# First chunk of the gated-delta recurrence: state products, residue, output accumulation and the semaphore counts around them

A Trainium2 kernel in raw Bass, reviewed for correctness before it was run.

## The reference

~~~python
import math
import jax, jax.numpy as jnp
from jax import lax
import numpy as np
D_MODEL = 1024
BATCH = 1
SEQ = 1024
DEPTH = 2
CHUNK = 64
N_META = 16
N_A_LAYERS = DEPTH // 2
N_B_LAYERS = DEPTH - N_A_LAYERS
GDN_HEADS = 8
GDN_HEAD_DIM = 128
GDN_WIDTH = GDN_HEADS * GDN_HEAD_DIM
CONV_WIDTH = 4
SB_HEADS = 16
SB_HEAD_DIM = 64
SB_WIDTH = SB_HEADS * SB_HEAD_DIM
SB_BLOCK = 128
D_FF = -(-(8 * D_MODEL) // (3 * 256)) * 256
GDN_IN_COLS = 4 * GDN_WIDTH + 2 * GDN_HEADS
EPS = 1e-6
kernel_name = "yoco_gdn_stickbreaking_hybrid"
def rms_norm(x, g):
    xf = x.astype(jnp.float32)
    y = xf * lax.rsqrt(jnp.mean(xf * xf, axis=-1, keepdims=True) + EPS)
    return (y * g.astype(jnp.float32)).astype(x.dtype)
def l2_normalize(x):
    return x * lax.rsqrt(jnp.sum(x * x, axis=-1, keepdims=True) + EPS)
def causal_depthwise_conv(x, w):
    L = x.shape[1]
    xp = jnp.pad(x, ((0, 0), (CONV_WIDTH - 1, 0), (0, 0)))
    return sum(xp[:, i:i + L] * w[i] for i in range(CONV_WIDTH))
def gated_delta_chunked(q, k, v, g, beta):
    b, nh, L, dk = q.shape
    dv = v.shape[-1]
    n = L // CHUNK
    q = q.reshape(b, nh, n, CHUNK, dk) * (dk ** -0.5)
    k = k.reshape(b, nh, n, CHUNK, dk)
    v = v.reshape(b, nh, n, CHUNK, dv)
    g = g.reshape(b, nh, n, CHUNK)
    beta = beta.reshape(b, nh, n, CHUNK)
    G = jnp.cumsum(g, axis=-1)
    incl = jnp.tril(jnp.ones((CHUNK, CHUNK), dtype=bool))
    strict = jnp.tril(jnp.ones((CHUNK, CHUNK), dtype=bool), -1)
    diff = G[..., :, None] - G[..., None, :]
    decay = jnp.where(incl, jnp.exp(jnp.where(incl, diff, 0.0)), 0.0)
    kk = jnp.einsum('bhnid,bhnjd->bhnij', k, k)
    lower = jnp.eye(CHUNK, dtype=q.dtype) + jnp.where(strict, beta[..., :, None] * decay * kk, 0.0)
    rhs = jnp.concatenate([beta[..., None] * v, (beta * jnp.exp(G))[..., None] * k], axis=-1)
    sol = lax.linalg.triangular_solve(lower, rhs, left_side=True, lower=True, unit_diagonal=True)
    u_base = sol[..., :dv]
    w_corr = sol[..., dv:]
    attn = jnp.einsum('bhnid,bhnjd->bhnij', q, k) * decay
    q_dec = q * jnp.exp(G)[..., None]
    g_last = G[..., -1]
    k_dec = k * jnp.exp(g_last[..., None] - G)[..., None]
    def step(S, inp):
        u_b, w_c, a_c, qd, kd, gl = inp
        u = u_b - jnp.einsum('bhcd,bhde->bhce', w_c, S)
        o = jnp.einsum('bhcd,bhde->bhce', qd, S) + jnp.einsum('bhij,bhje->bhie', a_c, u)
        S = S * jnp.exp(gl)[..., None, None] + jnp.einsum('bhcd,bhce->bhde', kd, u)
        return S, o
    xs = tuple(jnp.moveaxis(t, 2, 0) for t in (u_base, w_corr, attn, q_dec, k_dec, g_last))
    S0 = jnp.zeros((b, nh, dk, dv), dtype=q.dtype)
    _, o = lax.scan(step, S0, xs)
    return jnp.moveaxis(o, 0, 2).reshape(b, nh, L, dv)
def gdn_mixer(h, w_in, conv_w, a_log, dt_bias, onorm_g, w_out):
    b, L, _ = h.shape
    proj = h @ w_in
    qkv = jax.nn.silu(causal_depthwise_conv(proj[..., :3 * GDN_WIDTH], conv_w)).astype(jnp.float32)
    gate = proj[..., 3 * GDN_WIDTH:4 * GDN_WIDTH].astype(jnp.float32)
    a_in = proj[..., 4 * GDN_WIDTH:4 * GDN_WIDTH + GDN_HEADS].astype(jnp.float32)
    b_in = proj[..., 4 * GDN_WIDTH + GDN_HEADS:].astype(jnp.float32)
    heads = lambda t: t.reshape(b, L, GDN_HEADS, GDN_HEAD_DIM).transpose(0, 2, 1, 3)
    q = l2_normalize(heads(qkv[..., :GDN_WIDTH]))
    k = l2_normalize(heads(qkv[..., GDN_WIDTH:2 * GDN_WIDTH]))
    v = heads(qkv[..., 2 * GDN_WIDTH:])
    g = (-jnp.exp(a_log.astype(jnp.float32)) * jax.nn.softplus(a_in + dt_bias.astype(jnp.float32))).transpose(0, 2, 1)
    beta = jax.nn.sigmoid(b_in).transpose(0, 2, 1)
    front = (-N_META) % CHUNK
    back = (-(front + L)) % CHUNK
    p4 = ((0, 0), (0, 0), (front, back), (0, 0))
    p3 = ((0, 0), (0, 0), (front, back))
    o = gated_delta_chunked(jnp.pad(q, p4), jnp.pad(k, p4), jnp.pad(v, p4), jnp.pad(g, p3), jnp.pad(beta, p3))
    o = o[:, :, front:front + L].transpose(0, 2, 1, 3)
    o = o * lax.rsqrt(jnp.mean(o * o, axis=-1, keepdims=True) + EPS) * onorm_g.astype(jnp.float32)
    o = o * jax.nn.silu(gate.reshape(b, L, GDN_HEADS, GDN_HEAD_DIM))
    return o.reshape(b, L, GDN_WIDTH).astype(h.dtype) @ w_out
def shared_kv(h, norm_g, w_kv):
    b, L, _ = h.shape
    kv = (rms_norm(h, norm_g) @ w_kv).astype(jnp.float32).reshape(b, L, 2, SB_HEADS, SB_HEAD_DIM)
    return kv[:, :, 0].transpose(0, 2, 1, 3), kv[:, :, 1].transpose(0, 2, 1, 3)
def sb_mixer(h, k_sh, v_sh, w_q, w_o):
    b, L, _ = h.shape
    q = (h @ w_q).astype(jnp.float32).reshape(b, L, SB_HEADS, SB_HEAD_DIM).transpose(0, 2, 1, 3)
    pad = (-L) % SB_BLOCK
    Lp = L + pad
    p4 = ((0, 0), (0, 0), (0, pad), (0, 0))
    q, k, v = jnp.pad(q, p4), jnp.pad(k_sh, p4), jnp.pad(v_sh, p4)
    nb = Lp // SB_BLOCK
    q_blocks = q.reshape(b, SB_HEADS, nb, SB_BLOCK, SB_HEAD_DIM).transpose(2, 0, 1, 3, 4)
    key_pos = jnp.arange(Lp)
    scale = SB_HEAD_DIM ** -0.5
    def one_block(args):
        q_blk, blk = args
        q_pos = blk * SB_BLOCK + jnp.arange(SB_BLOCK)
        visible = key_pos[None, :] < q_pos[:, None]
        z = jnp.einsum('bhqd,bhkd->bhqk', q_blk, k) * scale
        log_beta = jax.nn.log_sigmoid(z)
        log_keep = jnp.where(visible, log_beta - z, 0.0)
        log_w = log_beta + lax.cumsum(log_keep, axis=3, reverse=True) - log_keep
        w = jnp.where(visible, jnp.exp(log_w), 0.0)
        return jnp.einsum('bhqk,bhkd->bhqd', w, v)
    o = lax.map(one_block, (q_blocks, jnp.arange(nb)))
    o = o.transpose(1, 2, 0, 3, 4).reshape(b, SB_HEADS, Lp, SB_HEAD_DIM)[:, :, :L]
    o = o.transpose(0, 2, 1, 3).reshape(b, L, SB_WIDTH).astype(h.dtype)
    return o @ w_o
def swiglu(h, w_gate_up, w_down):
    gu = h @ w_gate_up
    return (jax.nn.silu(gu[..., :D_FF]) * gu[..., D_FF:]) @ w_down
def setup_inputs(seed: int = 0) -> dict:
    key = jax.random.key(seed)
    ks = jax.random.split(key, 20)
    f32 = jnp.float32
    dense = lambda k, shape, fan_in: jax.random.normal(k, shape, f32) * (fan_in ** -0.5)
    gain = lambda k, shape: 1.0 + 0.02 * jax.random.normal(k, shape, f32)
    dt = jnp.exp(jax.random.uniform(ks[5], (N_A_LAYERS, GDN_HEADS), f32, math.log(1e-3), math.log(1e-1)))
    return {
        "x": jax.random.normal(ks[0], (BATCH, SEQ, D_MODEL), f32),
        "meta_tokens": jax.random.normal(ks[1], (N_META, D_MODEL), f32),
        "gdn_norm_g": gain(ks[2], (N_A_LAYERS, D_MODEL)),
        "gdn_w_in": dense(ks[3], (N_A_LAYERS, D_MODEL, GDN_IN_COLS), D_MODEL),
        "gdn_conv_w": dense(ks[4], (N_A_LAYERS, CONV_WIDTH, 3 * GDN_WIDTH), CONV_WIDTH),
        "gdn_a_log": jnp.log(jax.random.uniform(ks[6], (N_A_LAYERS, GDN_HEADS), f32, 1.0, 16.0)),
        "gdn_dt_bias": dt + jnp.log(-jnp.expm1(-dt)),
        "gdn_onorm_g": gain(ks[7], (N_A_LAYERS, GDN_HEAD_DIM)),
        "gdn_w_out": dense(ks[8], (N_A_LAYERS, GDN_WIDTH, D_MODEL), GDN_WIDTH),
        "kv_norm_g": gain(ks[9], (D_MODEL,)),
        "w_kv": dense(ks[10], (D_MODEL, 2 * SB_WIDTH), D_MODEL),
        "sb_norm_g": gain(ks[11], (N_B_LAYERS, D_MODEL)),
        "sb_w_q": dense(ks[12], (N_B_LAYERS, D_MODEL, SB_WIDTH), D_MODEL),
        "sb_w_o": dense(ks[13], (N_B_LAYERS, SB_WIDTH, D_MODEL), SB_WIDTH),
        "ffn_norm_g": gain(ks[14], (DEPTH, D_MODEL)),
        "ffn_w_gate_up": dense(ks[15], (DEPTH, D_MODEL, 2 * D_FF), D_MODEL),
        "ffn_w_down": dense(ks[16], (DEPTH, D_FF, D_MODEL), D_FF),
        "final_norm_g": gain(ks[17], (D_MODEL,)),
    }
def reference(x, meta_tokens, gdn_norm_g, gdn_w_in, gdn_conv_w, gdn_a_log, gdn_dt_bias,
              gdn_onorm_g, gdn_w_out, kv_norm_g, w_kv, sb_norm_g, sb_w_q, sb_w_o,
              ffn_norm_g, ffn_w_gate_up, ffn_w_down, final_norm_g):
    b = x.shape[0]
    meta = jnp.broadcast_to(meta_tokens.astype(x.dtype)[None], (b, N_META, D_MODEL))
    h = jnp.concatenate([meta, x], axis=1)
    k_sh = None
    v_sh = None
    for layer in range(DEPTH):
        if layer < N_A_LAYERS:
            h = h + gdn_mixer(rms_norm(h, gdn_norm_g[layer]), gdn_w_in[layer], gdn_conv_w[layer],
                              gdn_a_log[layer], gdn_dt_bias[layer], gdn_onorm_g[layer], gdn_w_out[layer])
        else:
            j = layer - N_A_LAYERS
            h = h + sb_mixer(rms_norm(h, sb_norm_g[j]), k_sh, v_sh, sb_w_q[j], sb_w_o[j])
        h = h + swiglu(rms_norm(h, ffn_norm_g[layer]), ffn_w_gate_up[layer], ffn_w_down[layer])
        if layer == N_A_LAYERS - 1:
            k_sh, v_sh = shared_kv(h, kv_norm_g, w_kv)
    return rms_norm(h, final_norm_g)[:, N_META:]
_drawn_inputs = setup_inputs
def setup_inputs(seed=0):
    import zlib
    import numpy as np
    out = dict(_drawn_inputs(seed))
    spreads = {}
    factors = {'gdn_onorm_g': 4.438,
     'kv_norm_g': 5.395,
     'sb_norm_g': 8.0,
     'ffn_norm_g': 3.021,
     'final_norm_g': 2.872}
    for name, (base, spread) in spreads.items():
        noise = np.random.default_rng([zlib.crc32(name.encode()), seed]).standard_normal(out[name].shape)
        drawn = base * np.exp(spread * noise) if base else spread * noise
        out[name] = __import__('jax').numpy.asarray(drawn.astype(out[name].dtype))
    for name, factor in factors.items():
        out[name] = (out[name] * factor).astype(out[name].dtype)
    return out
~~~

## The kernel before

This version passed the check below.

Parts that the change does not touch are left out, as marked.

~~~python
import concourse.bass as bass
from concourse import mybir
from contextlib import ExitStack
F32 = mybir.dt.float32
F32R = mybir.dt.float32r
BF16 = mybir.dt.bfloat16
ALU = mybir.AluOpType
ACT = mybir.ActivationFunctionType
D = 1024
KT = D // 128
SEQ = 1024
META = 16
L = SEQ + META
GH, GD = 8, 128
FF = 2816
EPS = 1e-6
C = 104
NC = L // C
HG = 4
GW = HG * C
LEVELS = 7
BELOW = [(2, 4, 26, 2), (4, 8, 13, 4), (8, 16, 6, 8), (16, 32, 3, 16), (32, 40, 2, 32)]
WIDTH = [52, 52, 48, 48, 64]
TXW = 2 * C + 256
NEG = -1e30
LOG_EXP = "natural_log_exp_and_others"
QB = SEQ // 128
PAIRS = 8
ALL_CH = [(0, 348), (348, 346), (694, 346)]
SEQ_CH = [(META, 512), (META + 512, 512)]
SEQ_NCH = [(META + 256 * i, 256) for i in range(4)]
FG = FF // 256
# ... lines 33 to 42 left out
P_IN = Phase(32, 4, ALL_CH, None)
P_GO = Phase(8, 4, ALL_CH, P_IN)
P_KV = Phase(16, 4, ALL_CH, P_GO)
P_Q = Phase(8, 4, SEQ_CH, P_KV)
P_O = Phase(8, 4, SEQ_CH, P_Q)
TAKEN0 = {P_IN: 6, P_GO: 102, P_KV: 126, P_Q: 174, P_O: 190}
SMALL = 15
OUT_BANK = [0, 2, 0, 2, 4, 6, 0, 2]
# ... lines 51 to 54 left out
CONSTS = 3 + sum(3 if w > 1 << v else 1 for v in range(LEVELS) for _, _, w in level_blocks(1 << v))
UNITS = [(h, i) for big in (7, 6, 5, 4) for h in range(2) for i in (big, 7 - big)]
NU = len(UNITS)
TURNS = [[(0, 1)], [(0, 2)], [(0, 3)], [(0, 3), (3, 1)], [(0, 4), (4, 1)], [(0, 4), (4, 2)], [(0, 4), (4, 3)],
         [(0, 3), (3, 3), (6, 2)]]
V_PARTS = [(0, 4), (4, 4), (8, 1)]
V_SLOT = {9: 0, 10: 1, 11: 2}
# ... lines 62 to 75 left out
TURN_NO = turn_numbers()
# ... lines 77 to 82 left out
X_OF = [0, 4, 1, 2, 5, 3, 6]
GP = 2 * FG
DOWN_K = [(0, 4), (4, 4), (8, 3)]
NP = GP + 4 * len(DOWN_K)
RING = (4, 5)
STEPS = [(p, i) for i in (0, 2, 6, 1, 3, 4, 5) for p in range(2)] + [(p, i) for p in range(2, GP) for i in range(7)]
# ... lines 89 to 91 left out
STEP_NO = {s: n for n, s in enumerate(STEPS)}
RAW_DONE = [max(STEP_NO[p, i] for i in range(7) if i != 5) for p in range(NP)]
REFILL_ORDER = [0, 1, 2, 3, 4, 6, 5]
BLOCKS = [(0, 0), (1, 0), (1, 1), (0, 1)]
KEPT = {0: 0, 1: 1, 6: 2, 3: 3, 2: 4, 4: 5, 5: 6}
# ... lines 97 to 102 left out
ADDS = [(p, i, w, r) for p, i in STEPS for w, r in adds(p, i)]
READ_FROM = [max([e + 1 for e in range(a) if ADDS[e][0] == v[0] and ADDS[e][2] == v[3]], default=0) for a, v in enumerate(ADDS)]
FIRST_ADD = {s: min([a for a, v in enumerate(ADDS) if v[:2] == s], default=None) for s in STEPS}
READ_OUT = [max([a + 1 for a, v in enumerate(ADDS) if STEP_NO[v[:2]] <= n], default=0) for n in range(len(STEPS))]
COMPLETE = {(p, b): max(a + 1 for a, v in enumerate(ADDS) if v[0] == p and v[2] == b) for p in range(NP) for b in BLOCKS}
COMPLETE_STEP = {(p, b): max(STEP_NO[v[:2]] for v in ADDS if v[0] == p and v[2] == b) for p in range(NP) for b in BLOCKS}
GATE_STEP = {k: 8 if k == (0, (0, 0)) else COMPLETE_STEP[k] for k in COMPLETE_STEP if k[0] < GP and k[0] % 2 == 0}
FINISH_AT = {}
# ... lines 111 to 117 left out
SUM_AT = {}
# ... lines 119 to 124 left out
SUM_NO = {s: n for n, s in enumerate([(0, 5), (0, 3), (1, 5), (1, 3), (0, 1), (1, 1), (0, 6), (1, 6)]
                                     + [s for n in sorted(SUM_AT) for s in SUM_AT[n]])}
INTO_NO = {s: n for n, s in enumerate([s for n in sorted(FINISH_AT) for s in FINISH_AT[n] if s[0] >= GP])}
TILE_ORDER = [0, 1, 2, 3, 4, 5, 7, 6]
# ... lines 129 to 140 left out
Y_AT = {len(STEPS) - 5: [0, 1], len(STEPS) - 3: [2, 3], len(STEPS) - 2: [4, 5]}
REFILL_AT = {STEP_NO[GP + 4 * c, 0] + (-3, -1, 1, 2, 4, 5, 7)[o]: (c, i) for c in range(len(DOWN_K)) for o, i in enumerate(REFILL_ORDER)}
def trunk(nc, x, meta_tokens, gdn_norm_g, gdn_w_in, gdn_conv_w, gdn_a_log, gdn_dt_bias, gdn_onorm_g,
# ... lines 144 to 146 left out
    s_in = nc.dram_tensor("s_in", (NC, 128, 32 * C), F32).ap()
    s_kh = nc.dram_tensor("s_kh", (8, 128, L), F32).ap()
    s_kl = nc.dram_tensor("s_kl", (8, 128, L), F32).ap()
    s_dv = nc.dram_tensor("s_dv", (8, 128, L), F32).ap()
    s_g = nc.dram_tensor("s_g", (NC, 8, C), F32).ap()
    s_a = [nc.dram_tensor(f"s_a{i}", (FG, 7, 128, n // 2), F32).ap() for i, n in ((0, L), (1, SEQ))]
    s_qh = nc.dram_tensor("s_qh", (8, 128, SEQ), F32).ap()
    s_ql = nc.dram_tensor("s_ql", (8, 128, SEQ), F32).ap()
# ... lines 155 to 164 left out
    with ctx:
        def sem(name):
            return ctx.enter_context(nc.semaphore(name))
        def keep(name, shape, dt=F32):
            return ctx.enter_context(nc.sbuf_tensor(name, shape, dt))
# ... lines 170 to 174 left out
        CONV, GN, ON, KVN, SBN, FN, FIN = 0, 96, 104, 105, 113, 121, 137
# ... lines 176 to 220 left out
        for m in mills:
            with ExitStack() as a:
                def ff(name, shape, dt=F32):
                    return a.enter_context(nc.sbuf_tensor(f"{name}_{m.layer}", shape, dt))
                def operand(q):
                    with ExitStack() as b:
                        m.QP[q] = b.enter_context(nc.sbuf_tensor(f"QP{q}_{m.layer}", [128, 4, 2, m.hn], F32R))
                    with ExitStack() as b:
                        m.QF[q] = b.enter_context(nc.sbuf_tensor(f"QF{q}_{m.layer}", [128, 4, 2, m.hn], F32))
                    ff(f"q_space{q}", [128, 8 * m.hn])
                if m.layer:
                    with ExitStack() as b:
                        gB1 = b.enter_context(nc.sbuf_tensor("gB1", [128, D], F32))
                        fo1 = b.enter_context(nc.sbuf_tensor("fo1", [128, 4, D], F32))
                        fsq1 = b.enter_context(nc.sbuf_tensor("fsq1", [128, 8], F32))
# ... lines 236 to 241 left out
                with ExitStack() as b:
                    m.QL3 = b.enter_context(nc.sbuf_tensor(f"QL3_{m.layer}", [128, 4, m.hn], F32R))
# ... lines 244 to 258 left out
                if m.layer:
                    m.sums = [m.sg[:, 0, 1, :], m.sg[:, 1, 1, :]]
                    m.sum_of = m.sums
                    with ExitStack() as b:
                        m.square = b.enter_context(nc.sbuf_tensor("sqt1", [128, m.hn], F32))
# ... lines 264 to 270 left out
        with ExitStack() as a:
            a.enter_context(nc.sbuf_tensor("y_pad", [128, 19168], F32))
            YB = a.enter_context(nc.sbuf_tensor("YB", [128, 2, 2, L], F32R))
            kraw, kWL, kWH = [None] * 4, [None] * 4, [None] * 4
            def kv_slot(s):
                with ExitStack() as b:
                    kraw[s] = b.enter_context(nc.sbuf_tensor(f"kraw{s}", [128, D], F32))
                kWL[s] = a.enter_context(nc.sbuf_tensor(f"kWL{s}", [128, D], F32R))
                kWH[s] = a.enter_context(nc.sbuf_tensor(f"kWH{s}", [128, D], F32R))
            kv_slot(0)
            kv_slot(1)
            a.enter_context(nc.sbuf_tensor("k_pad", [128, 64], F32))
            YA = a.enter_context(nc.sbuf_tensor("YA", [128, 6, 2, L], F32R))
# ... lines 284 to 289 left out
        with ExitStack() as a:
            def over_x(name, shape, dt=F32):
                return a.enter_context(nc.sbuf_tensor(name, shape, dt))
            with ExitStack() as b:
                xin = b.enter_context(nc.sbuf_tensor("xin", [128, 9, D], F32))
                prow = b.enter_context(nc.sbuf_tensor("prow", [128, 128], F32))
                prow2 = b.enter_context(nc.sbuf_tensor("prow2", [24, 128], F32))
                sqx = b.enter_context(nc.sbuf_tensor("sqx", [128, D], F32))
            with ExitStack() as b:
                b.enter_context(nc.sbuf_tensor("xpad", [128, KT, L], F32))
                obuf = b.enter_context(nc.sbuf_tensor("obuf", [128, 2, L], F32))
                with ExitStack() as e:
                    cin = e.enter_context(nc.sbuf_tensor("cin", [128, L + 3], F32))
                lastH = b.enter_context(nc.sbuf_tensor("lastH", [128, D], F32R))
                b.enter_context(nc.sbuf_tensor("cin_pad", [128, L + 3 - D], F32))
                cac = b.enter_context(nc.sbuf_tensor("cac", [128, L], F32))
                rsA = b.enter_context(nc.sbuf_tensor("rsA", [128, L], F32))
                with ExitStack() as e:
                    abT = e.enter_context(nc.sbuf_tensor("abT", [128, L], F32))
                lastL = b.enter_context(nc.sbuf_tensor("lastL", [128, D], F32R))
                b.enter_context(nc.sbuf_tensor("abT_pad", [128, L - D], F32))
                alog = b.enter_context(nc.sbuf_tensor("alog", [C, 8], F32))
                dtb = b.enter_context(nc.sbuf_tensor("dtb", [C, 8], F32))
                t80 = [b.enter_context(nc.sbuf_tensor(f"t80_{i}", [C, NC, 8], F32)) for i in range(3)]
                gts = b.enter_context(nc.sbuf_tensor("gts", [C, NC, 8], F32))
                gT = b.enter_context(nc.sbuf_tensor("gT", [8 * NC, C], F32))
            with ExitStack() as b:
                raw45 = [b.enter_context(nc.sbuf_tensor(f"raw{s}", [128, D], F32)) for s in (4, 5)]
# ... lines 318 to 321 left out
            AH = over_x("AH", [128, 2, L], F32R)
            AL = over_x("AL", [128, 2, L], F32R)
            with ExitStack() as b:
                b.enter_context(nc.sbuf_tensor("sqb_pad", [128, 64], F32))
                sqb = b.enter_context(nc.sbuf_tensor("sqb", [128, 2, KT, 348], F32))
        with ExitStack() as a:
            def att_x(name, shape, dt=F32):
                return a.enter_context(nc.sbuf_tensor(name, shape, dt))
# ... lines 330 to 339 left out
        with ExitStack() as a:
            def head_only(name, shape):
                return a.enter_context(nc.sbuf_tensor(name, shape, F32))
# ... lines 343 to 345 left out
            EG = [head_only(f"EG{g}", [128, GW]) for g in range(2)]
            sq = [head_only(f"sq{g}", [128, 2, GW]) for g in range(2)]
            rr = head_only("rr", [128, 2, GW])
            KQ = [head_only(f"KQ{g}", [128, HG, 2, C]) for g in range(2)]
            onx = head_only("onx", [128, KT, L])
        XH = keep("XH", [128, KT, L], F32R)
        XL = keep("XL", [128, KT, L], F32R)
        with ExitStack() as a:
            rs = a.enter_context(nc.sbuf_tensor("rs", [128, L], F32))
            sqa = a.enter_context(nc.sbuf_tensor("sqa", [128, L], F32))
            sqt = a.enter_context(nc.sbuf_tensor("sqt", [128, 512], F32))
        with ExitStack() as a:
            def gdn_const(name, shape, dt=F32):
                return a.enter_context(nc.sbuf_tensor(name, shape, dt))
# ... lines 360 to 371 left out
        with ExitStack() as a:
            def att(name, shape, dt=F32):
                return a.enter_context(nc.sbuf_tensor(name, shape, dt))
# ... lines 375 to 380 left out
            PB = [att("PB0", [128, 1152]), None]
# ... lines 382 to 395 left out
        with ExitStack() as a:
            def core(name, shape, dt=F32):
                return a.enter_context(nc.sbuf_tensor(name, shape, dt))
# ... lines 399 to 407 left out
            LT = pair("LT", [C, 5 * 256 + 160])
# ... lines 409 to 417 left out
            M = pair("M", [C, GW])
            TX = pair("TX", [128, TXW])
            X5 = pair("X5", [C, 256])
            MB = pair("MB", [C, 256])
            Ru = pair("Ru", [C, 512])
            S = pair("S", [128, 512])
# ... lines 424 to 427 left out
        with ExitStack() as a:
            raw = [a.enter_context(nc.sbuf_tensor(f"raw{s}", [128, D], F32)) for s in range(4)] + raw45
        WL = [keep(f"WL{s}", [128, D], F32R) for s in range(4)] + WL45
        WH = [keep(f"WH{s}", [128, D], F32R) for s in range(4)] + WH45
        raw, WL, WH = raw + kraw, WL + kWL, WH + kWH
        raw, WL, WH = raw + raw[3:4], WL + [lastL], WH + [lastH]
        YH = keep("YH", [128, KT, L], F32R)
        YL = keep("YL", [128, KT, L], F32R)
        PS = ctx.enter_context(nc.psum_tensor("PS", [128, 8, 512], F32))
# ... lines 437 to 456 left out
        SQ_END, R_END = 43, 7
# ... lines 458 to 472 left out
        def upper(t, v):
# ... lines 474 to 476 left out
            return t[..., 0:2 * b * count].rearrange(("p (m w) -> p m w" if len(t.shape) == 2 else "p h (m w) -> p h m w"),
                                                     w=2 * b)[..., 0:b]
        def split(t, v):
            return t.rearrange(("p (m w) -> p m w" if len(t.shape) == 2 else "p h (m w) -> p h m w"), w=BELOW[v][3])
        def since(ended, n):
            return ended[0], ended[1] + n
        spare = iter([(cs[n][g], NC) for n in "ss kk tr ft ks up op oss us r sq m0 eg vt kn dm nt att kd uf".split() for g in range(2)]
                     + [(cs[n][g], 6 * NC) for n in "x xu xc u lt".split() for g in range(2)]
                     + [(cs[n][g], 2 * NC) for n in "qk rn dec oc orn on".split() for g in range(2)]
                     + [(cs[n][g], NC - 1) for n in "sp sm2 snew".split() for g in range(2)])
        for m in mills:
            (m.f_sum, m.f_hi, m.f_lo, m.f_mm, m.f_t, m.f_d, m.f_s, m.f_g, m.f_r, m.f_a, m.f_x, m.f_h, m.q_a, m.q_b, m.q_c, m.q_lo,
             m.q_t, m.q_p, m.q_g, m.d_hi, m.d_lo, m.st_a, m.st_b, m.st_c, m.st_d) = (next(spare) for _ in range(25))
# ... lines 490 to 509 left out
        PARTS = [2] * 8 + [1] * 8 + [2] * 8
# ... lines 511 to 529 left out
        TILES = [(0, META, 8)] + [(META + 128 * t, 128, t) for t in range(8)]
        IN_JOBS = [(h, s) for h in range(GH) for s in range(3)] + [(h, 3) for h in range(GH)]
        QKV = 3 * GH
        LAST = len(IN_JOBS) - 1
        LAST_BANK = [3, 1, 3]
        LAST_SLOT = 10
        GO_ORDER = [(0, 0), (1, 0), (0, 1), (1, 1), (2, 0), (2, 1), (3, 0), (3, 1), (0, 2), (1, 2), (2, 2), (3, 2)] + [(l, ch) for l in range(4, 8) for ch in range(3)]
        GO_BANK = [6, 7, 2, 3, 0, 1, 6, 7, 4, 5] + [i % 6 for i in range(8, 10)] + [i % 6 for i in range(12, 24)]
        GO_PREV = [max([v for v in range(i) if GO_BANK[v] == GO_BANK[i]], default=-1) for i in range(24)]
        PLACE = {P_GO: {lc: i for i, lc in enumerate(GO_ORDER)},
                 P_O: {(l, ch): 2 * l + ch for l in range(8) for ch in range(2)}}
        X_GROUP = [0, 0, 1, 1, 2, 2, 2, 3, 3]
        ON_POOL = (2, 4, 6, 8)
        OPENED = {(0, 0): 1, (1, 0): 2, (0, 1): 3, (1, 1): 4, (0, 2): 5, (1, 2): 6}
        Y_NEED = [(3, 1), (4, 3), (5, 4)]
        @block.sync
        def _(sp):
# ... lines 547 to 584 left out
            for c in range(1, NC):
                for g in range(2):
                    sp.wait_ge(cs["eg"][g], c)
                    sp.wait_ge(cs["dm"][g], c)
                sp.dma_start(gBc[:, :, :], s_g[c:c + 1].broadcast_to([128, 8, C])).then_inc(c_gb, 16)
                for g in range(2):
                    sp.wait_ge(cs["kn"][g], c)
                    sp.wait_ge(cs["sq"][g], c)
                sp.dma_start(Xqk[:, :, :], s_in[c, :, 0:16 * C].rearrange("p (t j) -> p t j", j=C)).then_inc(c_load, 16)
                for g in range(2):
                    sp.wait_ge(cs["tr"][g], c)
                sp.dma_start(Xv[:, :, :], s_in[c, :, 16 * C:24 * C].rearrange("p (t j) -> p t j", j=C)).then_inc(c_loadv, 16)
                if c > 1:
                    gate_load(c - 2)
            gate_load(NC - 2)
            for g in range(2):
                sp.wait_ge(cs["up"][g], NC - 1)
                sp.wait_ge(cs["r"][g], NC - 1)
                sp.wait_ge(cs["att"][g], NC)
                sp.wait_ge(cs["op"][g], NC - 1)
                sp.wait_ge(cs["sp"][g], NC - 1)
                sp.wait_ge(cs["ks"][g], NC - 1)
                sp.wait_ge(cs["lt"][g], 6 * (NC - 1))
            def weight(ph, l):
                s = 6 + l % 4 if ph in (P_KV, P_Q) else l % 4
# ... lines 610 to 680 left out
            def load_pair(j):
                KL, KH, QS = keys_of(j)
# ... lines 683 to 727 left out
        def _(pool):
# ... lines 729 to 769 left out
            def squares(h, g):
                pool.wait_ge(c_load, 16 * (h + 1))
                if h:
                    pool.wait_ge(cs["ss"][g], h)
                src = Xqk[:, :, :].rearrange("p (w h) j -> p w h j", w=2)[:, :, HG * g:HG * g + HG, :]
                pool.tensor_tensor(sq[g][:, :, :].rearrange("p w (h j) -> p w h j", h=HG), src, src,
                                   ALU.mult).then_inc(cs["sq"][g], 1)
            def keep_in(j):
                h, s = IN_JOBS[j]
# ... lines 779 to 786 left out
            def mask(c, k, g):
                if k == 1:
                    pool.wait_ge(cs["nt"][g], c + 1)
                    if c == 0:
                        pool.wait_ge(lt0, g + 1)
# ... lines 792 to 804 left out
            def first_mask(h, g):
                pool.wait_ge(cs["nt"][g], h + 1)
                if h > 1:
                    pool.wait_ge(cs["up"][g], h - 1)
                pool.tensor_tensor(by_head(U[h % 2][g][:, :]), by_head(NT[h % 2][g][:, :]),
                                   lvl[:, 0, :].unsqueeze(1).broadcast_to([C, HG, C]), ALU.mult).then_inc(cs["m0"][g], 1)
            def decayed(h, g, w):
                dst = (Kde, Qd)[w][h % 2][g]
                pool.wait_ge(cs["kn"][g], h + 1)
                pool.wait_ge(cs["eg"][g], h + 1)
                if h > 1:
                    pool.wait_ge(cs[("ks", "op")[w]][g], h - 1)
                pool.tensor_tensor(by_head(dst[:, :]), KQ[g][:, :, w, :], by_head(EG[g][:, :]), ALU.mult).then_inc(cs["qk"][g], 1)
            def fade(t, g):
                pool.wait_ge(cs["op"][g], t + 1)
                pool.wait_ge(cs["eg"][g], t + 1)
                if t:
                    pool.wait_ge(cs["snew"][g], t)
                else:
                    pool.wait_ge(c_s0, 6)
                pool.tensor_tensor(by_head(S[g][:, :]), by_head(S[g][:, :]),
                                   egl[:, t % 3, HG * g:HG * g + HG].unsqueeze(2).broadcast_to([128, HG, 128]),
                                   ALU.mult).then_inc(cs["sm2"][g], 1)
            for c in range(-1, NC + 1):
                levels, t, h = 0 <= c < NC, c - 1, c + 1
# ... lines 830 to 863 left out
                if c == -1:
                    pool.wait_ge(mm_chunk, P_GO.mm0)
                    for g in range(2):
                        pool.memset(MB[g][:, :], 0.0).then_inc(c_s0, 1)
                    decayed(0, 0, 0)
                if head:
# ... lines 870 to 872 left out
                if c == -1:
                    for g in range(2):
                        pool.memset(S[g][:, :], 0.0).then_inc(c_s0, 1)
                        pool.memset(X5[g][0:64, :], 0.0).then_inc(c_s0, 1)
            t0, n = ALL_CH[1]
            for g in range(2):
# ... lines 879 to 981 left out
        def _(act):
# ... lines 983 to 1039 left out
            def norms(h, g):
                act.wait_ge(cs["ss"][g], h + 1)
                if g or h:
                    act.wait_ge(cs["kn"][1 - g], h + g)
# ... lines 1044 to 1073 left out
            def decays(h, g):
# ... lines 1075 to 1077 left out
                if h > 2:
                    act.wait_ge(cs["sm2"][g], h - 2)
                act.activation(by_head(EG[g][:, :]), gBc[:, HG * g:HG * g + HG, :], ACT.Exp)
                act.activation(egl[:, h % 3, HG * g:HG * g + HG].unsqueeze(2), gBc[:, HG * g:HG * g + HG, C - 1:C],
                               ACT.Exp).then_inc(cs["eg"][g], 1)
            def masked(h, g):
                act.wait_ge(cs["dm"][g], h + 1)
                act.activation(kdx[g][:, :], kdx[g][:, :], ACT.Exp).then_inc(cs["dec"][g], 1)
                if h:
                    act.activation(dec[g][:, :], dec[g][:, :], ACT.Exp).then_inc(cs["dec"][g], 1)
            def values(h, g):
                act.wait_ge(cs["tr"][g], h + 1)
                if h > 1:
                    act.wait_ge(cs["r"][g], h - 1)
                act.activation(V[h % 2][g][:, :], PS[0:C, 7, :], ACT.Copy).then_inc(cs["vt"][g], 1)
            def copy_x(c, v, g):
                act.wait_ge(cs["x"][g], 6 * c + v + 1)
                if v < 5:
                    act.activation(TX[g][:, :], PS[:, 2 * g, 0:TXW], ACT.Copy).then_inc(cs["xc"][g], 1)
                else:
                    if c == 0:
                        act.wait_ge(c_s0, 6)
                    x4 = X5[g][64:C, :].rearrange("p (q h a) -> p q h a", q=2, h=2)
                    act.activation(x4[:, :, 0, :], PS[64:C, 2 * g, 0:128].rearrange("p (q a) -> p q a", q=2), ACT.Copy)
# ... lines 1102 to 1109 left out
            def result(t, g):
                act.wait_ge(cs["op"][g], t + 1)
                if t:
                    act.wait_ge(cs["oss"][g], t)
                    act.wait_ge(cs["on"][g], 2 * t)
                act.activation(osq[g][:, :], PS[:, 4 + g, 0:GW], ACT.Square).then_inc(cs["oc"][g], 1)
                act.activation(o[g][:, :], PS[:, 4 + g, 0:GW], ACT.Copy).then_inc(cs["oc"][g], 1)
            def result_norm(t, g):
                act.wait_ge(cs["oss"][g], t + 1)
                if t:
                    act.wait_ge(cs["on"][g], 2 * t)
# ... lines 1121 to 1123 left out
            def high(ch, g):
                t0, n = ALL_CH[ch]
                if ch == 0:
                    act.wait_ge(cs["qk"][g], 2 * NC)
                    act.wait_ge(cs["tr"][g], NC)
                act.wait_ge(cs["on"][0], 2 * (-(-(t0 + n) // C)))
                act.wait_ge(cs["on"][1], 2 * (-(-(t0 + n) // C)))
# ... lines 1131 to 1412 left out
        def _(dve):
# ... lines 1414 to 1500 left out
            def first_differences(h, g):
                dve.wait_ge(c_gb, 16 * (h + 1))
                if h:
                    dve.wait_ge(cs["att"][g], h)
                    dve.wait_ge(cs["kd"][g], h)
                for i in range(HG):
                    y = dve.scalar_tensor_tensor(dec[g][:, i * C:(i + 1) * C], gBc[0:C, HG * g + i, :],
# ... lines 1508 to 1510 left out
            def unit(h, g):
                dve.wait_ge(cs["rn"][g], 2 * h + 2)
                dve.wait_ge(c_load, 16 * (h + 1))
                if h:
                    dve.wait_ge(cs["tr"][g], h)
                    dve.wait_ge(cs["qk"][g], 2 * h)
                dve.tensor_tensor(KQ[g][:, :, 0, :], Xqk[:, 8 + HG * g:8 + HG * g + HG, :], by_head(rr[:, 1, :]), ALU.mult)
# ... lines 1518 to 1564 left out
            def differences(h, g):
                if h:
                    first_differences(h, g)
                dve.tensor_tensor(kdx[g][:, :].unsqueeze(2), gBc[0:C, HG * g:HG * g + HG, C - 1:C],
                                  sm[:, h, HG * g:HG * g + HG].unsqueeze(2), ALU.subtract).then_inc(cs["dm"][g], 1)
            def scores(h, g):
                b0, p = (4 if g else 6), h % 2
                dve.wait_ge(cs["kk"][g], h + 1)
                dve.wait_ge(cs["dec"][g], 2 * h + 2 if h else 1)
                if h > 1:
                    dve.wait_ge(cs["lt"][g], 6 * (h - 1))
                    dve.wait_ge(cs["m0"][g], h - 1)
                    dve.wait_ge(cs["op"][g], h - 1)
                for i in range(HG):
                    y = dve.scalar_tensor_tensor(NT[p][g][:, i * C:(i + 1) * C], PS[0:C, b0 + i // 2, 2 * C * (i % 2):2 * C * (i % 2) + C],
                                                 sm[:, h, 8 + HG * g + i:9 + HG * g + i], dec[g][:, i * C:(i + 1) * C],
                                                 ALU.mult, ALU.mult)
                y.then_inc(cs["nt"][g], 1)
                dve.tensor_tensor(attn[p][g][:, :].rearrange("p (b h j) -> p b h j", b=2, h=2),
                                  PS[0:C, b0:b0 + 2, 0:GW].rearrange("p b (h w j) -> p b h w j", h=2, w=2)[:, :, :, 1, :],
                                  dec[g][:, :].rearrange("p (b h j) -> p b h j", b=2, h=2), ALU.mult).then_inc(cs["att"][g], 1)
            def keys(h, g):
                dve.wait_ge(cs["tr"][g], h + 1)
                dve.wait_ge(cs["dec"][g], 2 * h + 1 if h else 2)
                if h > 1:
                    dve.wait_ge(cs["sp"][g], h - 1)
                dve.tensor_tensor(by_head(Kd[h % 2][g][:, :]), by_head(PS[0:C, 6, :]),
                                  kdx[g][:, :].unsqueeze(2).broadcast_to([C, HG, 128]), ALU.mult).then_inc(cs["kd"][g], 1)
            def first_m(h, g):
                dve.wait_ge(cs["ft"][g], h + 1)
                if h == 0:
                    dve.wait_ge(c_s0, 2)
                ps3 = by_head(PS[0:C, 2 * g + 1, 0:GW])
                dve.tensor_tensor(split(by_head(MB[g][:, :])[:, :, 0:52], 0), lower(ps3, 0),
# ... lines 1599 to 1601 left out
            def add_u(c, v, g):
# ... lines 1603 to 1613 left out
                else:
                    dst = by_head(U[c % 2][g][0:64, :])[:, :, 64:C]
                    dve.tensor_tensor(dst, by_head(PS[0:64, 2 * g, 0:160]), dst, ALU.add).then_inc(cs["uf"][g], 1)
            def residue(t, g):
                dve.wait_ge(cs["ks"][g], t + 1)
                dve.wait_ge(cs["vt"][g], t + 1)
                if t:
                    dve.wait_ge(cs["sp"][g], t)
                dve.tensor_tensor(Ru[g][:, :], V[t % 2][g][:, :], PS[0:C, 4 + g, :], ALU.subtract).then_inc(cs["r"][g], 1)
            def updates(t, g):
                dve.wait_ge(cs["up"][g], t + 1)
                dve.tensor_tensor(by_head(Ru[g][:, :]), by_head(PS[0:C, 4 + g, :]),
                                  sm[:, t, 16 + HG * g:16 + HG * g + HG].unsqueeze(2).broadcast_to([C, HG, 128]),
                                  ALU.mult).then_inc(cs["us"][g], 1)
            def state(t, g):
                dve.wait_ge(cs["sp"][g], t + 1)
                dve.wait_ge(cs["sm2"][g], t + 1)
                dve.tensor_tensor(S[g][:, :], PS[:, 6 + g, :], S[g][:, :], ALU.add).then_inc(cs["snew"][g], 1)
            def gated(t, g):
                dve.wait_ge(cs["orn"][g], 2 * t + 2)
# ... lines 1634 to 1649 left out
            for c in range(-1, NC + 1):
                levels, t, h = 0 <= c < NC, c - 1, c + 1
                tail, head = 0 <= t, h < NC
                if tail:
                    residue(t, 1)
                if t > 0:
                    gated(t - 1, 0)
# ... lines 1657 to 1709 left out
                    keys(h, 0)
                if c == -1:
                    last_taken(2)
                if levels:
                    residue(c, 0)
                if tail:
                    gated(t, 1)
# ... lines 1717 to 1858 left out
            def scan(U):
                n = z_place(U)[1]
                dve.wait_ge(t_km, U + 1)
                P = P_of(U)[:, 0:n][:, ::-1]
# ... lines 1863 to 1948 left out
        def _(pe):
# ... lines 1950 to 2028 left out
            def key_sums(h, g):
                b0 = 4 if g and h else 6
                pe.wait_ge(cs["sq"][g], h + 1)
                if g == 0 and h:
                    pe.wait_ge(cs["kd"][1], h)
                    pe.wait_ge(cs["vt"][1], h)
                if g == 1 and h > 1:
                    pe.wait_ge(cs["oc"][0], 2 * h - 2)
                    pe.wait_ge(cs["oc"][1], 2 * h - 2)
                elif g == 1 and h:
                    pe.wait_ge(cs["att"][1], h)
                elif g == 1:
                    pe.wait_ge(cs["rn"][0], 1)
                pe.matmul(PS[:, b0, 0:GW], ones[:, :], sq[g][:, 0, :], start=True, stop=True)
                pe.matmul(PS[:, b0 + 1, 0:GW], ones[:, :], sq[g][:, 1, :], start=True, stop=True).then_inc(cs["ss"][g], 1)
            decay_products(0)
            decay_products(1)
# ... lines 2046 to 2057 left out
            pe.matmul(PS[0:C, 7, 0:8 * NC], tri[:, :], gts[:, :, :].rearrange("p c h -> p (c h)"), start=True, stop=True)
            pe.matmul(PS[0:8 * NC, 6, 0:C], gts[:, :, :].rearrange("p c h -> p (c h)"), tri[:, :], start=True, stop=True).then_inc(sml, 1)
            def last_chunk(ch):
                t0, n = ALL_CH[ch]
# ... lines 2062 to 2068 left out
            last_chunk(0)
            def hd(t, h, w=C):
                return t[:, h * w:(h + 1) * w]
            def key_products(h, g):
# ... lines 2073 to 2078 left out
                if h > 1 and g == 0:
                    pe.wait_ge(cs["snew"][0], h - 1)
                    pe.wait_ge(cs["snew"][1], h - 1)
                if h > 1 and g == 1:
                    pe.wait_ge(cs["orn"][0], 2 * h - 3)
                    pe.wait_ge(cs["orn"][1], 2 * h - 3)
                for i in range(HG):
                    m = pe.matmul(PS[0:C, b0 + i // 2, 2 * C * (i % 2):2 * C * (i % 2) + 2 * C], KQ[g][:, i, 0, :],
                                  KQ[g][:, i, :, :].rearrange("p w j -> p (w j)"), start=True, stop=True)
                m.then_inc(cs["kk"][g], 1)
            def turned(h, g):
                if g:
                    pe.wait_ge(cs["kn"][1], h + 1)
                    pe.wait_ge(cs["kd"][0], h + 1)
                    pe.wait_ge(cs["vt"][0], h + 1)
                else:
                    pe.wait_ge(cs["att"][0], h + 1)
                    pe.wait_ge(c_loadv, 16 * (h + 1))
                for i in range(HG):
                    pe.transpose(PS[0:C, 6, i * 128:(i + 1) * 128], KQ[g][:, i, 0, :], ident[:, :])
                for i in range(HG):
                    m = pe.transpose(PS[0:C, 7, i * 128:(i + 1) * 128], Xv[:, HG * g + i, :], ident[:, :])
                m.then_inc(cs["tr"][g], 1)
            def first_t(h, g):
                pe.wait_ge(cs["m0"][g], h + 1)
                if h:
                    pe.wait_ge(cs["xc"][g], 6 * h)
                else:
                    pe.wait_ge(taken, TAKEN0[P_GO])
                for i in range(HG):
                    m = pe.transpose(PS[0:C, 2 * g + 1, i * C:(i + 1) * C], hd(U[h % 2][g], i), ident[0:C, 0:C])
                m.then_inc(cs["ft"][g], 1)
            def level_x(c, v, g):
                if v < 5:
                    n = WIDTH[v]
                    if v < 4:
# ... lines 2115 to 2117 left out
                        elif c:
                            pe.wait_ge(cs["uf"][g], c)
                    else:
                        pe.wait_ge(cs["u"][g], 6 * c + v + 1)
# ... lines 2122 to 2158 left out
                m.then_inc(cs["xu"][g], 1)
            def from_state(t, g):
                pe.wait_ge(cs["qk"][g], 2 * t + 1)
                if t:
                    pe.wait_ge(cs["snew"][g], t)
                else:
                    pe.wait_ge(c_s0, 6)
                pe.wait_ge(cs["att"][1], min(t + 2, NC))
                if t == NC - 1:
                    pe.wait_ge(cs["orn"][g], 2 * t - 1)
                for i in range(HG):
                    m = pe.matmul(PS[0:C, 4 + g, i * 128:(i + 1) * 128], hd(Kde[t % 2][g], i), hd(S[g], i, 128), start=True, stop=True)
                m.then_inc(cs["ks"][g], 1)
            def solved(t, g):
                pe.wait_ge(cs["r"][g], t + 1)
                pe.wait_ge(cs["uf"][g], t + 1)
                for i in range(HG):
                    m = pe.matmul(PS[0:C, 4 + g, i * 128:(i + 1) * 128], hd(U[t % 2][g], i), hd(Ru[g], i, 128), start=True, stop=True)
                m.then_inc(cs["up"][g], 1)
            def outputs(t, g):
                pe.wait_ge(cs["us"][g], t + 1)
                pe.wait_ge(cs["qk"][g], 2 * t + 2)
                pe.wait_ge(cs["att"][g], t + 1)
                for i in range(HG):
                    y = PS[:, 4 + g, i * C:(i + 1) * C]
                    pe.matmul(y, hd(S[g], i, 128), hd(Qd[t % 2][g], i), start=True, stop=False)
                    m = pe.matmul(y, hd(Ru[g], i, 128), hd(attn[t % 2][g], i), start=False, stop=True)
                m.then_inc(cs["op"][g], 1)
            def to_state(t, g):
                pe.wait_ge(cs["kd"][g], t + 1)
                pe.wait_ge(cs["us"][g], t + 1)
                if t + 2 < NC:
                    pe.wait_ge(cs["rn"][0], 2 * t + 5)
                else:
                    pe.wait_ge(cs["kd"][1], NC)
                    pe.wait_ge(cs["vt"][1], NC)
                for i in range(HG):
                    m = pe.matmul(PS[:, 6 + g, i * 128:(i + 1) * 128], hd(Kd[t % 2][g], i, 128), hd(Ru[g], i, 128), start=True, stop=True)
                m.then_inc(cs["sp"][g], 1)
            def output_sums(t, g):
                pe.wait_ge(cs["oc"][g], 2 * t + 2)
                if t + 2 < NC:
                    pe.wait_ge(cs["rn"][1], 2 * t + 5)
                pe.matmul(PS[:, 4 + g, 0:GW], ones[:, :], osq[g][:, :], start=True, stop=True).then_inc(cs["oss"][g], 1)
            def go_chunk(l, ch):
                t0, n = ALL_CH[ch]
# ... lines 2205 to 2210 left out
                for g in range(2):
                    if i < 2:
                        pe.wait_ge(cs["snew"][g], NC - 1)
                    elif i == 2:
                        pe.wait_ge(cs["uf"][g], NC)
                    elif i == 8:
                        pe.wait_ge(cs["orn"][g], 2 * NC - 1)
# ... lines 2218 to 2220 left out
            for c in range(-1, NC + 1):
                levels, t, h = 0 <= c < NC, c - 1, c + 1
                tail, head = 0 <= t, h < NC
                if levels:
                    first_t(c, 1)
                if tail:
                    from_state(t, 1)
                if levels:
                    level_x(c, 0, 0)
# ... lines 2230 to 2295 left out
                    last_chunk(2)
                if levels:
                    level_u(c, 4, 0)
                    from_state(c, 0)
                    level_x(c, 5, 0)
                    level_x(c, 5, 1)
                if c == NC - 1:
# ... lines 2303 to 2309 left out
            def mill(m):
# ... lines 2311 to 2343 left out
                def half_total(h):
                    pe.wait_ge(acc_r, ACC0[ph] + ph.nch * 7 - (0 if m.layer == 0 or h else 1))
                    if m.layer:
                        pe.matmul(m.total(h), ones[:, :], m.sum_of[h], start=True, stop=True).then_inc(ss_r, 1)
                    else:
                        pe.wait_ge(*drained(h))
# ... lines 2350 to 2357 left out
            def scores(U):
                j, u = divmod(U, NU)
                h, i = UNITS[u]
                KL, KH, QS = keys_of(j)
# ... lines 2362 to 2388 left out
            def turn(U, g):
# ... lines 2390 to 2396 left out
                P = P_of(U)
# ... lines 2398 to 2511 left out
_INS = ["x", "meta_tokens", "gdn_norm_g", "gdn_w_in", "gdn_conv_w", "gdn_a_log", "gdn_dt_bias", "gdn_onorm_g",
        "gdn_w_out", "kv_norm_g", "w_kv", "sb_norm_g", "sb_w_q", "sb_w_o", "ffn_norm_g", "ffn_w_gate_up",
        "ffn_w_down", "final_norm_g"]
def kernel(**inputs):
# ... lines 2516 to 2521 left out
    for name in _INS:
        a = _np.ascontiguousarray(inputs[name])
        arrays[f"in_{name}"] = a
        args.append(nc.dram_tensor(f"in_{name}", a.shape, _mybir.dt.from_np(a.dtype), kind="ExternalInput").ap())
    out = nc.dram_tensor("out_0", (1, SEQ, D), _mybir.dt.float32, kind="ExternalOutput").ap()
# ... lines 2527 to 2530 left out
~~~

## The change

The recurrent state is zero on entry to chunk 0, so its product with the decayed keys is zero and the residue equals the values. The change drops `from_state` and `residue` for chunk 0, feeds `V[0][g]` straight into `solved`, and lets `outputs` start its accumulation with the attention term. `ks` and `r` therefore count one fewer, so every wait on them and their ending values in the `spare` list are shifted. The freed buffers and banks get replacement waits where the old ones had provided the order.

~~~diff
--- before.py
+++ after.py
@@ -479,12 +479,12 @@
         def split(t, v):
             return t.rearrange(("p (m w) -> p m w" if len(t.shape) == 2 else "p h (m w) -> p h m w"), w=BELOW[v][3])
         def since(ended, n):
             return ended[0], ended[1] + n
-        spare = iter([(cs[n][g], NC) for n in "ss kk tr ft ks up op oss us r sq m0 eg vt kn dm nt att kd uf".split() for g in range(2)]
+        spare = iter([(cs[n][g], NC) for n in "ss kk tr ft up op oss us sq m0 eg vt kn dm nt att kd uf".split() for g in range(2)]
                      + [(cs[n][g], 6 * NC) for n in "x xu xc u lt".split() for g in range(2)]
                      + [(cs[n][g], 2 * NC) for n in "qk rn dec oc orn on".split() for g in range(2)]
-                     + [(cs[n][g], NC - 1) for n in "sp sm2 snew".split() for g in range(2)])
+                     + [(cs[n][g], NC - 1) for n in "sp sm2 snew ks r".split() for g in range(2)])
         for m in mills:
             (m.f_sum, m.f_hi, m.f_lo, m.f_mm, m.f_t, m.f_d, m.f_s, m.f_g, m.f_r, m.f_a, m.f_x, m.f_h, m.q_a, m.q_b, m.q_c, m.q_lo,
              m.q_t, m.q_p, m.q_g, m.d_hi, m.d_lo, m.st_a, m.st_b, m.st_c, m.st_d) = (next(spare) for _ in range(25))
             m.x_raw = [next(spare) for _ in range(7)]
@@ -598,13 +598,13 @@
                     gate_load(c - 2)
             gate_load(NC - 2)
             for g in range(2):
                 sp.wait_ge(cs["up"][g], NC - 1)
-                sp.wait_ge(cs["r"][g], NC - 1)
+                sp.wait_ge(cs["r"][g], NC - 2)
                 sp.wait_ge(cs["att"][g], NC)
                 sp.wait_ge(cs["op"][g], NC - 1)
                 sp.wait_ge(cs["sp"][g], NC - 1)
-                sp.wait_ge(cs["ks"][g], NC - 1)
+                sp.wait_ge(cs["ks"][g], NC - 2)
                 sp.wait_ge(cs["lt"][g], 6 * (NC - 1))
             def weight(ph, l):
                 s = 6 + l % 4 if ph in (P_KV, P_Q) else l % 4
                 sp.dma_start(slot3(raw[s]), weights_of(ph, l)).then_inc(raw_in[s], 16)
@@ -811,10 +811,12 @@
             def decayed(h, g, w):
                 dst = (Kde, Qd)[w][h % 2][g]
                 pool.wait_ge(cs["kn"][g], h + 1)
                 pool.wait_ge(cs["eg"][g], h + 1)
-                if h > 1:
-                    pool.wait_ge(cs[("ks", "op")[w]][g], h - 1)
+                if h > 1 and w:
+                    pool.wait_ge(cs["op"][g], h - 1)
+                elif h > 2:
+                    pool.wait_ge(cs["ks"][g], h - 2)
                 pool.tensor_tensor(by_head(dst[:, :]), KQ[g][:, :, w, :], by_head(EG[g][:, :]), ALU.mult).then_inc(cs["qk"][g], 1)
             def fade(t, g):
                 pool.wait_ge(cs["op"][g], t + 1)
                 pool.wait_ge(cs["eg"][g], t + 1)
@@ -1086,10 +1088,12 @@
                 if h:
                     act.activation(dec[g][:, :], dec[g][:, :], ACT.Exp).then_inc(cs["dec"][g], 1)
             def values(h, g):
                 act.wait_ge(cs["tr"][g], h + 1)
-                if h > 1:
-                    act.wait_ge(cs["r"][g], h - 1)
+                if h == 2:
+                    act.wait_ge(cs["up"][g], 1)
+                elif h > 2:
+                    act.wait_ge(cs["r"][g], h - 2)
                 act.activation(V[h % 2][g][:, :], PS[0:C, 7, :], ACT.Copy).then_inc(cs["vt"][g], 1)
             def copy_x(c, v, g):
                 act.wait_ge(cs["x"][g], 6 * c + v + 1)
                 if v < 5:
@@ -1614,12 +1618,11 @@
                 else:
                     dst = by_head(U[c % 2][g][0:64, :])[:, :, 64:C]
                     dve.tensor_tensor(dst, by_head(PS[0:64, 2 * g, 0:160]), dst, ALU.add).then_inc(cs["uf"][g], 1)
             def residue(t, g):
-                dve.wait_ge(cs["ks"][g], t + 1)
+                dve.wait_ge(cs["ks"][g], t)
                 dve.wait_ge(cs["vt"][g], t + 1)
-                if t:
-                    dve.wait_ge(cs["sp"][g], t)
+                dve.wait_ge(cs["sp"][g], t)
                 dve.tensor_tensor(Ru[g][:, :], V[t % 2][g][:, :], PS[0:C, 4 + g, :], ALU.subtract).then_inc(cs["r"][g], 1)
             def updates(t, g):
                 dve.wait_ge(cs["up"][g], t + 1)
                 dve.tensor_tensor(by_head(Ru[g][:, :]), by_head(PS[0:C, 4 + g, :]),
@@ -1649,9 +1652,9 @@
                                   XH[:, HG * g:HG * g + HG, t0:t0 + n].bitcast(F32), ALU.subtract).then_inc(x_lo, 1)
             for c in range(-1, NC + 1):
                 levels, t, h = 0 <= c < NC, c - 1, c + 1
                 tail, head = 0 <= t, h < NC
-                if tail:
+                if t > 0:
                     residue(t, 1)
                 if t > 0:
                     gated(t - 1, 0)
                 if levels:
@@ -1709,9 +1712,9 @@
                 if head:
                     keys(h, 0)
                 if c == -1:
                     last_taken(2)
-                if levels:
+                if levels and c:
                     residue(c, 0)
                 if tail:
                     gated(t, 1)
                 if head:
@@ -2158,32 +2161,35 @@
                                       U[c % 2][g][:, i * C + 64:(i + 1) * C], start=True, stop=True)
                 m.then_inc(cs["xu"][g], 1)
             def from_state(t, g):
                 pe.wait_ge(cs["qk"][g], 2 * t + 1)
-                if t:
-                    pe.wait_ge(cs["snew"][g], t)
-                else:
-                    pe.wait_ge(c_s0, 6)
+                pe.wait_ge(cs["snew"][g], t)
                 pe.wait_ge(cs["att"][1], min(t + 2, NC))
                 if t == NC - 1:
                     pe.wait_ge(cs["orn"][g], 2 * t - 1)
                 for i in range(HG):
                     m = pe.matmul(PS[0:C, 4 + g, i * 128:(i + 1) * 128], hd(Kde[t % 2][g], i), hd(S[g], i, 128), start=True, stop=True)
                 m.then_inc(cs["ks"][g], 1)
             def solved(t, g):
-                pe.wait_ge(cs["r"][g], t + 1)
+                if t:
+                    pe.wait_ge(cs["r"][g], t)
+                else:
+                    pe.wait_ge(cs["vt"][g], 1)
+                    pe.wait_ge(cs["att"][1], 2)
                 pe.wait_ge(cs["uf"][g], t + 1)
+                right = Ru[g] if t else V[0][g]
                 for i in range(HG):
-                    m = pe.matmul(PS[0:C, 4 + g, i * 128:(i + 1) * 128], hd(U[t % 2][g], i), hd(Ru[g], i, 128), start=True, stop=True)
+                    m = pe.matmul(PS[0:C, 4 + g, i * 128:(i + 1) * 128], hd(U[t % 2][g], i), hd(right, i, 128), start=True, stop=True)
                 m.then_inc(cs["up"][g], 1)
             def outputs(t, g):
                 pe.wait_ge(cs["us"][g], t + 1)
                 pe.wait_ge(cs["qk"][g], 2 * t + 2)
                 pe.wait_ge(cs["att"][g], t + 1)
                 for i in range(HG):
                     y = PS[:, 4 + g, i * C:(i + 1) * C]
-                    pe.matmul(y, hd(S[g], i, 128), hd(Qd[t % 2][g], i), start=True, stop=False)
-                    m = pe.matmul(y, hd(Ru[g], i, 128), hd(attn[t % 2][g], i), start=False, stop=True)
+                    if t:
+                        pe.matmul(y, hd(S[g], i, 128), hd(Qd[t % 2][g], i), start=True, stop=False)
+                    m = pe.matmul(y, hd(Ru[g], i, 128), hd(attn[t % 2][g], i), start=(t == 0), stop=True)
                 m.then_inc(cs["op"][g], 1)
             def to_state(t, g):
                 pe.wait_ge(cs["kd"][g], t + 1)
                 pe.wait_ge(cs["us"][g], t + 1)
@@ -2222,9 +2228,9 @@
                 levels, t, h = 0 <= c < NC, c - 1, c + 1
                 tail, head = 0 <= t, h < NC
                 if levels:
                     first_t(c, 1)
-                if tail:
+                if t > 0:
                     from_state(t, 1)
                 if levels:
                     level_x(c, 0, 0)
                     level_x(c, 0, 1)
@@ -2295,9 +2301,10 @@
                 if c == -1:
                     last_chunk(2)
                 if levels:
                     level_u(c, 4, 0)
-                    from_state(c, 0)
+                    if c:
+                        from_state(c, 0)
                     level_x(c, 5, 0)
                     level_x(c, 5, 1)
                 if c == NC - 1:
                     go_chunk(*GO_ORDER[1])
~~~

## The check

The check is the build for the chip, then a run in the instruction-level simulator with its race detector on. The run must end, and the outputs must be finite and agree with the reference within bounds. The ways it can end:

A. it passes
B. a data race: two accesses to the same memory (SBUF, PSUM or DRAM) that nothing orders, a PSUM bank conflict among them
C. a semaphore race: a wait that different increments can meet, or an increment or clear that is not ordered with a wait and can change what the wait sees
D. deadlock or hang: instructions wait on each other for ever, whether the build finds the cycle, the simulator stops, or the run times out
E. NaN or inf turns up in an output or on the way
F. wrong values: finite, but they differ from the reference by more than the check allows
G. a read of memory that was never written or still holds another tile's data, or an access out of bounds
H. the build refuses the kernel: no space, an operand or instruction that the hardware rules do not allow, or a check of the builder such as low-precision accumulation
I. the chip stops the program with an error

## The review, before the run

NC = 1040 // 104 = 10.

**Counts of `ks` and `r`.** `from_state(c, 0)` runs for c = 1..9 and `from_state(t, 1)` for t = 1..9. The `residue` calls match. Each semaphore ends at 9, and the spare list gives `NC - 1`. Chunk t now brings the count to t.
- `residue` waits for `ks` at t, and `solved` waits for `r` at t.
- The sync engine's tail waits for `NC - 2`, which is still chunk 8.
- `decayed` waits for `ks` at h-2, which is `from_state(h-2)`.
- `values` waits for `r` at h-2, which is `residue(h-2)`.

Each wait names the same event as before. No visible wait on either name keeps the old count.

**`V[0]`.** It is written by `values(0, g)` on ACT and now read by PE in `solved(0, g)`, after `pe.wait_ge(cs["vt"][g], 1)`. The next writer is `values(2, g)`, which now waits for `up` at 1, the completion of that matmul. From chunk 2 on the reader is `residue` again, and `r` covers it.

**Could waiting for `up` close a cycle?** `values(2, g)` already waits for `tr` at 3. `turned(2, 0)` needs `att[0]` at 3, hence `key_products(2, 0)`, which waits for both `snew` at 1. Those need `sp`, `us` and `up` at 1. The new wait is therefore implied by an existing one, and no cycle is added.

**`Kde`.** Chunk 0's copy is written but never read. `decayed(2, g, 0)` overwrites it without a `ks` wait. It does wait for `kn` at 3, and `unit(2, g)` waits for `qk` at 4, so both earlier chunks' writes are complete. For h = 3, `ks` at 1 is `from_state(1)`, the reader of `Kde[1]`. With w = 1 the `op` branch is unchanged.

**Banks 4 and 5.** `from_state(0)` had carried `att[1]` at 2, which protects the read by `scores(1, 1)`. `solved(0, g)` now makes that wait itself before its first write. `updates(0)` follows `up`, `outputs(0)` follows `us`, and the ACT read follows `op`.

**Accumulation.** At t = 0 the only matmul per head has `start=True, stop=True`. Later chunks start with S and then use `start=False`. The four column groups of a bank are opened and closed in turn, as before.

**`S`.** Pool still clears it. `fade(0)` waits for `c_s0` at 6 and multiplies zero by a finite decay. `state(0)` follows `sm2`, and `from_state(1)` follows `snew` at 1. Nothing reads `S` earlier.

**Dropped PE wait on `c_s0`.** PE also uses `X5`, whose rows 0:64 Pool clears. ACT waits for `c_s0` at 6 before writing its part of `X5` in chunk 0, so the `xc` completion should carry that order. `MB` is covered by `first_m`, which waits for `c_s0` at 2.

**`Ru`.** Its first write is now `updates(0)`, after `up`. `residue(1)` waits for `sp` at 1, as it did before. Nothing reads `Ru` while it is unwritten.

**Shapes and numerics.** `V` receives the [104, 512] PSUM block, so 128-wide head slices match the old `Ru` slices. V minus zero is V, so chunk 0 keeps its value. `V`'s declaration is not visible; it is taken as F32, since it feeds a subtraction into an F32 `Ru`.

**Reordered `spare` list.** The total stays at 68, but the feed-forward roles get different semaphores. Counting 25 roles, `x_raw` for layer 0 moves from `eg1, vt0, vt1, kn0, kn1, dm0, dm1` to `kn1, dm0, dm1, nt0, nt1, att0, att1`. PE still waits for `att` at 10 in `outputs(9)`. A load incrementing it before then would be unordered with that wait. The old list had a nearly as late wait, `vt` in `residue(9, 1)`, and the sync engine waits for `att` at NC before its later loads. This reassignment deserves the least trust, because the load schedule is not visible.

Chances: A 0.86, B 0.04, C 0.04, D 0.02, E 0.005, F 0.015, G 0.01, H 0.005, I 0.005.

Forecast: A

## The result

The version passed the check. It also gave the right result on a Trainium2 chip.

## Which parts matter

Each of these was run through the same check:

- the change without its part at lines 1090 to 1621 (from `if h > 1:`) of the kernel before: deadlocked ("DeadlockException: Deadlock detected! / simulate(): machine quiescent with 28 timeline(s) still parked — deadlock: /   core 0 I-1243: parked on SemWait { wait: SyncWait { sync_type: semaphore, id: 164, ant_name: Some("c_op0"), wait_mode: sem_ge_imm, wait_value: Some(2), wait_reg: None }, receive_overhead_ns: 8 }")
- the change without its part at lines 2162 to 2176 (from `if t:`) of the kernel before: deadlocked ("DeadlockException: Deadlock detected! / simulate(): machine quiescent with 9 timeline(s) still parked — deadlock: /   core 0 I-1183: parked on SemWait { wait: SyncWait { sync_type: semaphore, id: 164, ant_name: Some("c_op0"), wait_mode: sem_ge_imm, wait_value: Some(1), wait_reg: None }, receive_overhead_ns: 8 }")
- the change without its part at lines 2184 to 2299 (from `pe.matmul(y, hd(S[g], i, 128), hd(Qd[t % 2][g], i), start=True, stop=F`) of the kernel before: failed with a data race ("PsumBankConflict: PSUM bank conflict (core 0): DVE READ(PS) and the earlier PE WRITE(PS) both use PSUM bank 4, partitions 0-31, and nothing orders them: the earlier instruction is PE instruction #2769 and engine DVE is only synchronized with PE instructions through #2765. Two engines may not access one 2048-byte PSUM bank within the same 32-partition quadrant at the same time, reads included and whether or not their bytes overlap (here partitions 0-103 on PE and 0-103 on DVE): the bank is one single-ported RAM per partition and the hardware does not arbi")

## Why

**Counts.** NC is 10. With chunk 0's `from_state` and `residue` gone, `ks` and `r` end at 9, and chunk t brings each to t. Producers and consumers were renumbered together: `dve.wait_ge(cs["ks"][g], t)` in `residue`, `pe.wait_ge(cs["r"][g], t)` in `solved`, and h-2 in `decayed` and `values`. Each of these waits still names the same event. The three partial versions show what happens when only one side moves.

**Consumer left at the old count (`values` and `residue` restored).** `residue(1, 0)` stands in DVE's trip c = 1 and asks for `ks` at 2. By then `from_state(1, 0)` has given only 1. The next increment is `from_state(2, 0)`, in PE's trip c = 2. It waits for `snew` at 2, which goes back through `state(1)`, `to_state(1)`, `updates(1)` and `solved(1)` to `r` at 1, which is `residue(1, 0)` itself. So DVE waits for PE and PE waits for DVE. The tool reported a deadlock and printed a timeline parked on `c_op0` at 2, whose second increment is `outputs(1, 0)`. That fits this chain. This part also holds the `values` wait; the run does not separate the two.

**`from_state` and `solved` restored.** `solved(0, g)` comes first in the chain and asks for `r` at 1, which is now `residue(1, g)`. That needs `from_state(1, g)`, which needs `snew` at 1. `snew` needs `sp`, then `us`, then `up` at 1, which `solved(0, g)` itself must give. The run deadlocked with a timeline parked on `c_op0` at 1, as expected.

**Producer left in place (`outputs` and the two `from_state` guards restored).** PE then counts `ks` once for chunk 0, so `residue(t)` waiting for t is released by `from_state(t-1)`. The tool reported a DVE read of bank 4 against an earlier PE write, partitions 0-103, with nothing ordering them. `residue(t, 0)` reading `PS[0:C, 4 + g, :]` while `from_state(t, 0)` writes it fits that. The run does not name the trip, nor separate the `outputs` edit from the guards.

**Buffers that lost their old order.** `V[0]` is now read by PE. `pe.wait_ge(cs["vt"][g], 1)` orders the read after the write, and `act.wait_ge(cs["up"][g], 1)` holds back the rewrite at h == 2. Banks 4 and 5 are read by `scores(1, 1)`. The order once carried by `from_state(0)` is now in `pe.wait_ge(cs["att"][1], 2)` inside `solved`. No run left out one of these waits alone, so whether each is needed is not shown; the review found the `up` wait already implied through `tr`.

**Chunk 0's numbers.** The state is zero, so the residue equals V and the state term of the output is zero. `start=(t == 0)` makes the attention matmul open its own accumulation. With `start=False` there, it would add onto whatever an earlier matmul left where the written bits are set; not run.

**Clearing of `S`.** Pool's `fade(0)` still waits for `c_s0` at 6. PE first reads `S` in `from_state(1)`, after `snew` at 1, so PE's own dropped wait was not needed for `S`.

**The spare list.** `since` adds to the ending value, so leaving `ks` and `r` at `NC` would put later targets one too high for whichever role inherits them; not run. The reordering also gives new semaphores to feed-forward roles, from the ninth entry of the list on. The passing run shows this is accepted, but the loads that use them are not visible. The `decayed` and sync-engine edits also have no run of their own.

## On a chip

The version gave the right result on a Trainium2 chip, but one correct run does not show that every possible timing is safe. The PSUM page of the Trainium skill reports that colliding reads can return wrong data near the edge of the overlap even when no error is raised, so the order of accesses to banks 4 and 5 must come from the waits in the code, which the simulator's race detector checked.

## The review in hindsight

The forecast was right. The deciding step was the recount: "Chunk t now brings the count to t", followed by matching each wait on `ks` and `r` to the event it had named before. All three partial runs fail where that match is broken, on the waiting side in two and on the incrementing side in one.

The review also closed the substitutes with specific lines: `vt` and `up` for `V[0]`, and `att[1]` at 2 for the banks. It showed that the new `up` wait was already implied through `tr`, `key_products` and `snew`, so it could add no cycle.

Its least trusted place, the shifted semaphores in the spare list, did no harm in the passing run. It counted those roles correctly and said that the load schedule was not visible. No real flaw in the reasoning stands out.

## What to carry to other kernels

When an instruction is dropped from the first trip of a recurrence and nothing makes up its increment, the semaphore it incremented ends one lower, so its increments, every wait on it and any recorded ending value must be renumbered together if each wait is to name the same event. A consumer left at the old count can close a deadlock through the recurrence, and a producer left in place can release its reader one trip early. Then list what the removed instruction ordered besides its own data, such as a bank's last reader or a buffer's reuse, and find the wait that now does it.
